# A change to a kernel

A Trainium2 kernel in Tile for eight cores. Each change is traced through the code before it is run; then its result is given, and at the end why.

## The inputs

From the reference program:

~~~python
D_MODEL = 1024
BATCH = 1
SEQ = 1024
DEPTH = 1
ATT_HEADS = 4
ATT_HEAD_DIM = 128
ATT_WIDTH = ATT_HEADS * ATT_HEAD_DIM
IDX_HEADS = 8
IDX_DIM = 64
TOPK_MAX = 256
Q_BLOCK = 128
GLA_HEADS = 4
GLA_DK = 64
GLA_DV = 128
GLA_WIDTH = GLA_HEADS * GLA_DV
GLA_GATE_RANK = 16
GLA_TAU = 16.0
GLA_CHUNK = 64
D_MIX = ATT_WIDTH + GLA_WIDTH
D_FF = ((8 * D_MODEL + 2) // 3 + 255) // 256 * 256
N_MOD = 6
NORM_EPS = 1e-6
IN_SPLITS = (ATT_WIDTH, ATT_WIDTH, ATT_WIDTH,
             IDX_HEADS * IDX_DIM, IDX_DIM, IDX_HEADS,
             GLA_HEADS * GLA_DK, GLA_HEADS * GLA_DK,
             GLA_WIDTH, GLA_WIDTH, GLA_GATE_RANK)
D_IN = sum(IN_SPLITS)
kernel_name = 'hymba_dsa_gla_adaln_block'
_drawn_inputs = setup_float32
def setup_float32(seed: int = 0) -> dict:
    key = jax.random.key(0)
    ks = jax.random.split(key, 16)
    def nrm(k, shape, scale):
        return jax.random.normal(k, shape, jnp.float32) * scale
    return {
        'x': nrm(ks[0], (BATCH, SEQ, D_MODEL), 1.0),
        'c': nrm(ks[1], (BATCH, D_MODEL), 1.0),
        'w_mod': nrm(ks[2], (DEPTH, D_MODEL, N_MOD * D_MODEL), D_MODEL ** -0.5),
        'b_mod': nrm(ks[3], (DEPTH, N_MOD * D_MODEL), 0.02),
        'norm1_g': 1.0 + nrm(ks[4], (DEPTH, D_MODEL), 0.02),
        'w_in': nrm(ks[5], (DEPTH, D_MODEL, D_IN), D_MODEL ** -0.5),
        'w_gate2': nrm(ks[6], (DEPTH, GLA_GATE_RANK, GLA_HEADS * GLA_DK), GLA_GATE_RANK ** -0.5),
        'b_gate2': nrm(ks[7], (DEPTH, GLA_HEADS * GLA_DK), 0.02),
        'att_out_g': 1.0 + nrm(ks[8], (DEPTH, ATT_WIDTH), 0.02),
        'gla_out_g': 1.0 + nrm(ks[9], (DEPTH, GLA_DV), 0.02),
        'w_out': nrm(ks[10], (DEPTH, D_MIX, D_MODEL), D_MIX ** -0.5),
        'norm2_g': 1.0 + nrm(ks[11], (DEPTH, D_MODEL), 0.02),
        'w_gate_up': nrm(ks[12], (DEPTH, D_MODEL, 2 * D_FF), D_MODEL ** -0.5),
        'w_down': nrm(ks[13], (DEPTH, D_FF, D_MODEL), D_FF ** -0.5),
        'final_g': 1.0 + nrm(ks[14], (D_MODEL,), 0.02),
    }
def setup_float32(seed=0):
    import zlib
    import numpy as np
    out = dict(_drawn_inputs(seed))
    spreads = {}
    factors = {'b_gate2': 8.0, 'att_out_g': 7.739, 'gla_out_g': 7.802, 'norm2_g': 4.763, 'final_g': 2.906}
    for name, (base, spread) in spreads.items():
        noise = np.random.default_rng([zlib.crc32(name.encode()), seed]).standard_normal(out[name].shape)
        drawn = base * np.exp(spread * noise) if base else spread * noise
        out[name] = jnp.asarray(drawn.astype(out[name].dtype))
    for name, factor in factors.items():
        out[name] = (out[name] * factor).astype(out[name].dtype)
    return out
def setup_inputs():
    return {k: jnp.asarray(v).astype(jnp.bfloat16) for k, v in setup_float32(0).items()}
~~~

## The kernel

This version passes the check below. Parts that the changes do not touch are left out, as marked.

~~~python
import numpy as np
import concourse.bass as bass
from concourse import mybir
BF = mybir.dt.bfloat16
F32 = mybir.dt.float32
F32R = mybir.dt.float32r
AF = mybir.ActivationFunctionType
OP = mybir.AluOpType
ET = mybir.EngineType
G = [list(range(8))]
EPS = 1e-6
NROUND = 5
NW = 11
# ... lines 14 to 32 left out
def _const_table():
    i = np.arange(128)
    same = (i[:, None] // 64) == (i[None, :] // 64)
    tri = ((i[:, None] <= i[None, :]) & same).astype(np.float32)
    mid = (i // 64) * 64 + 31
    dmat = tri - ((i[:, None] <= mid[None, :]) & same).astype(np.float32)
    low = (i[None, :] <= i[:, None]).astype(np.float32)
    sel = np.zeros((128, 8), np.float32)
    sel[0:32, 0] = 1.0
    sel[64:96, 1] = 1.0
    sel[0:64, 2] = 1.0
    sel[96:128, 3] = 1.0
    sel[32:128, 4] = 1.0
    sel[32:64, 5] = 1.0
    sel[:, 6] = 1.0
# ... lines 48 to 52 left out
    return np.concatenate([tri, dmat, low, sel, rnd], axis=1)
def kernel(tc, ins, outs):
    nc = tc.nc
    out = outs[0]
    V, S, T, P, SY = nc.vector, nc.scalar, nc.tensor, nc.gpsimd, nc.sync
# ... lines 58 to 62 left out
    with tc.manual_schedule(engines={ET.PE, ET.DVE, ET.Activation, ET.SP}), \
            tc.sbuf_pool(name="sb", bufs=1) as sb, tc.psum_pool(name="ps", bufs=1) as ps:
        def big():
            return ps.tile([128, 1024], F32, name="big", tag="big", bufs=2)
        def sm(shape=(128, 512), dt=F32):
            return ps.tile(list(shape), dt, name="sm", tag="sm", bufs=2)
        def jk():
            return sb.tile([128, 1024], BF, name="junk", tag="junk", bufs=2)
        def wait_for(dma, gate):
            tc.add_manual_dep(dma.ins, gate.ins.name, mybir.DependencyInfo(mybir.DependencyClass.Sync, mybir.DependencyReason.DATA), reason="queue order")
        def allgather(dst, src, stream, gate=False):
            with tc.collective(replica_groups=G, shared_outs=[dst], sems=1, stream=stream) as cc:
                (recv,) = cc.sems
                inc = cc.remote_dma_broadcast_einops(dst, src, remote_sem=recv, repeat="R p f -> S p R f")
                if gate:
                    gt_ = sb.tile([1, 1], F32, name="gate", tag="gate", bufs=2)
                    g = tc.keep_in_program_order(P.memset(gt_[:], 0.0))
                cc.wait_inc(recv, inc, acquire=[dst])
            return g if gate else None
        def rsq(o, v, scale=1.0, bias=None):
            l = sb.tile([128, o.shape[-1]], F32, name="ln", tag=f"ln{o.shape[-1]}", bufs=2)
            S.activation(l[:], v, AF.Ln, scale=scale, bias=0.0 if bias is None else bias)
            S.activation(o, l[:], AF.Exp, scale=-0.5)
        epsc = sb.tile([128, 1], F32, name="epsc")
        P.memset(epsc[:], EPS)
        c80 = sb.tile([128, 1], F32, name="c80")
        P.memset(c80[:], 80.0)
        pid = nc.sync.partition_id()
        x = sb.tile([128, 1024], BF, name="x", tag="x")
        S.dma_start(out=x[:], in_=ins["x"][0])
        identf = sb.tile([128, 128], F32, name="identf")
        S.dma_start(out=identf[:], in_=itab[:, :])
        NV = 77
        cv = sb.tile([8, 128], BF, name="cv")
        S.dma_start(out=cv[:], in_=ins["c"][0].rearrange("(b p) -> b p", p=128))
        S.preload_act_table_set("natural_log_exp_and_others")
        vecs = sb.tile([NV, 128], BF, name="vecs")
        P.memset(vecs[0:8, :], 0.0)
        S.dma_start(out=vecs[8:56, :], in_=ins["b_mod"][0].rearrange("(b p) -> b p", p=128))
        S.dma_start(out=vecs[56:64, :], in_=ins["norm1_g"][0].rearrange("(b p) -> b p", p=128))
        wm1 = sb.tile([128, 8, 256], BF, name="wm1", tag="w", bufs=NW)
        wmod = ins["w_mod"][0].rearrange("(k p) n -> p k n", p=128)
        for k in range(0, 8, 4):
            SY.dma_start(out=wm1[:, k:k + 4, :], in_=wmod[:, k:k + 4, bass.ds(pid * 256, 256)])
        win = ins["w_in"][0].rearrange("(k p) n -> p k n", p=128)
        wi = sb.tile([128, 8, 584], BF, name="wi", tag="kTa")
        for k in range(0, 8, 2):
            SY.dma_start(out=wi[:, k:k + 2, :], in_=win[:, k:k + 2, 1536:2120])
        cst = sb.tile([128, CW], F32, name="cst")
        pt = sb.tile([128, 24], F32, name="pt")
        def wload(src, k, n, ks, eng=SY, gate=None):
            t = sb.tile([128, 4096], BF, name="wc", tag="w", bufs=NW)[:, 0:k * n].rearrange("p (k n) -> p k n", k=k)
            for a in range(0, k, ks):
                d = eng.dma_start(out=t[:, a:a + ks, :], in_=src[:, a:a + ks, :])
                if gate is not None and a == 0:
                    wait_for(d, gate)
            return t
        identb = sb.tile([128, 128], BF, name="identb")
        V.tensor_copy(identb[:], identf[:])
# ... lines 122 to 128 stand in the diff
        tri = cst[:, 0:128]
        dmat = cst[:, 128:256]
        low = cst[:, 256:384]
        sel = cst[:, 384:392]
        rnd = cst[:, 392:392 + 3 * NROUND + 11]
        def warm(n):
            p = big()
            for _ in range(n):
                T.matmul(p[:, 0:512], lhsT=identb[:], rhs=x[:, 0:512], start=True, stop=True)
        c_p = sm((128, 8), BF)
        T.transpose(c_p[:], cv[:], identb[0:8, 0:8])
# ... lines 140 to 153 stand in the diff
        V.tensor_copy(chl[:, :, 0], scf[:])
        V.tensor_tensor(chl[:, :, 1], scf[:], chl[:, :, 0], op=OP.subtract)
        r1 = sb.tile([128, 1], F32, name="r1")
        rsq(r1[:], ss1[:], 1.0 / 1024, epsc[:])
        def mod_gemv(wt, nb, name, gate=False):
            p = ps.tile([128, nb, 2], F32, name="mp", tag="acc") if gate else sm((128, nb, 2))
# ... lines 160 to 165 left out
            V.tensor_tensor(o[:], ph[:], p[:, :, 1], op=OP.add)
# ... lines 167 to 171 left out
        V.tensor_scalar(drf[:], identf[:], r1[:], None, op0=OP.mult)
        drh = sb.tile([128, 2, 128], BF, name="drh")
        V.tensor_copy(drh[:, 0, :], drf[:])
        V.tensor_tensor(drh[:, 1, :], drf[:], drh[:, 0, :], op=OP.subtract)
        warm(3)
        xt_p = [sm(), sm()]
# ... lines 178 to 184 stand in the diff
        SY.dma_start(out=vecs[72:76, :], in_=ins["att_out_g"][0].rearrange("(b p) -> b p", p=128))
        SY.dma_start(out=vecs[76:77, :], in_=ins["gla_out_g"][0:1, :])
        wlr = sb.tile([128, 8, 16], BF, name="wlr")
        wait_for(SY.dma_start(out=wlr[:], in_=win[:, :, 3656:3672]), gate1)
        wg2 = sb.tile([16, 256], BF, name="wg2")
        SY.dma_start(out=wg2[:], in_=ins["w_gate2"][0])
        bg2 = sb.tile([1, 256], BF, name="bg2")
        SY.dma_start(out=bg2[:], in_=ins["b_gate2"][0:1, :])
# ... lines 193 to 205 stand in the diff
        V.tensor_tensor(A1[:], m1f[:, 8:16], vt[:, 16:24], op=OP.add)
        V.scalar_tensor_tensor(A1[:], A1[:], 1.0, vt[:, 56:64], op0=OP.add, op1=OP.mult)
        V.tensor_tensor(sh1[:], m1f[:, 0:8], vt[:, 8:16], op=OP.add)
        hf = sb.tile([128, 8, 128], F32, name="hf", tag="fB")
        hh = sb.tile([128, 8, 128], BF, name="hh", tag="hh")
        hl = sb.tile([128, 8, 128], BF, name="hl", tag="hl")
        for k in range(4):
            S.activation(hf[:, k, :], xt_p[0][:, k * 128:(k + 1) * 128], AF.Identity, scale=A1[:, k:k + 1], bias=sh1[:, k:k + 1])
        for k in range(4, 8):
            V.tensor_scalar(hf[:, k, :], xt_p[1][:, (k - 4) * 128:(k - 3) * 128], A1[:, k:k + 1], sh1[:, k:k + 1], op0=OP.mult, op1=OP.add)
        S.copy(hh[:, 0:4, :], hf[:, 0:4, :])
        V.tensor_copy(hh[:, 4:8, :], hf[:, 4:8, :])
        for s_ in (slice(4, 8), slice(0, 4)):
# ... lines 219 to 224 stand in the diff
            T.matmul(ki_p, lhsT=wk2[:, k].rearrange("p a b -> p (a b)"), rhs=HX[u][:, k, :], start=(n == 0), stop=(n == 15))
        ki = sb.tile([128, 128], F32R, name="ki")
        V.tensor_copy(ki[:], ki_p)
        kia = sb.tile([128, 8, 128], F32R, name="kia", tag="kia")
        gate2 = allgather(kia[:], ki[:], "ki", True)
        for n, (u, k) in enumerate(KO):
            T.matmul(wx_p, lhsT=HX[u][:, k, :], rhs=wi[:, k, 576:584], start=(n == 0), stop=(n == 15))
        wx = sb.tile([128, 8], F32, name="wx")
        V.tensor_copy(wx[:], wx_p)
        qi_p = [sm(), sm()]
        for t in range(4):
            for n, (u, k) in enumerate(KO):
                T.matmul(qi_p[t // 2][:, (t % 2) * 128:(t % 2 + 1) * 128], lhsT=wi[:, k, t * 128:(t + 1) * 128], rhs=HX[u][:, k, :], start=(n == 0), stop=(n == 15))
# ... lines 238 to 243 stand in the diff
                src = qi_p[t2][b0, 0:256].rearrange("p (t i) -> p t i", t=2)
                if t2:
# ... lines 246 to 269 stand in the diff
        wgus = ins["w_gate_up"][0].rearrange("(k p) n -> p k n", p=128)
        wgu = []
        for h in range(0, 2816, 512):
            w = min(512, 2816 - h)
            wgu.append([wload(wgus[:, :, o + h:o + h + w], 8, w, 2) for o in (0, 2816)])
        fg = sb.tile([128, 1024], BF, name="fg")
        SY.dma_start(out=fg[:], in_=ins["final_g"][:].unsqueeze(0).to_broadcast([128, 1024]))
        wds = ins["w_down"][0].rearrange("(k p) n -> p k n", p=128)
        wd = [wload(wds[:, k:min(k + 4, 22), :], min(4, 22 - k), 1024, 1) for k in range(0, 22, 4)]
        def proj_t(w, n_):
            p = sm()
# ... lines 281 to 284 left out
        def proj(w, n_):
            p = sm((128, n_))
            for k in range(8):
                T.matmul(p[:], lhsT=hh[:, k, :], rhs=w[:, k, 0:n_], start=(k == 0), stop=(k == 7))
            return p
        def vt2():
            v2_p = sm((128, NV - 64), BF)
# ... lines 292 to 298 stand in the diff
            p = sm((16, 128))
# ... lines 300 to 305 stand in the diff
            T.matmul(z[:], lhsT=onesb[0:1, :], rhs=bg2[:], start=False, stop=True)
            z_p.append(z)
        def gate_a3():
            S.activation(az[:], z_p[0][:], AF.Abs)
# ... lines 310 to 333 stand in the diff
            S.activation(ee[:, :, 0:6], gb["e"][:, :, 0:6], AF.Exp, scale=-1.0 / 16)
            S.activation(kvs[:, 128:130], gb["e"][:, :, 6], AF.Copy, scale=-1.0 / 16)
        qe = sb.tile([128, 256], BF, name="qe")
        ke = sb.tile([128, 256], BF, name="ke")
        def proj_into(p, w):
            for k in range(8):
                T.matmul(p, lhsT=hh[:, k, :], rhs=w[:, k, :], start=(k == 0), stop=(k == 7))
        def proj_t_into(p, w):
            for t in range(4):
                for k in range(8):
# ... lines 344 to 351 stand in the diff
            p = big()
            pj["k"], pj["v"] = p[:, 0:512], p[:, 512:1024]
            proj_t_into(pj["k"], w_k)
            proj_into(pj["v"], w_v)
        def proj_c():
            p = big()
            pj["q"], pj["go"] = p[:, 0:512], p[:, 512:1024]
            proj_t_into(pj["q"], w_q)
            proj_into(pj["go"], w_go)
        def gla_qk():
            gq_p = pj["gqk"]
            V.scalar_tensor_tensor(qe[:], gq_p[:, 0:256], 0.125, ep[:], op0=OP.mult, op1=OP.mult)
            V.tensor_tensor(ke[:], gq_p[:, 256:512], en[:], op=OP.mult)
        gv = sb.tile([128, 512], BF, name="gv")
        kt = sb.tile([128, 2, 128], BF, name="kt")
        sx = sb.tile([128, 2, 128], F32, name="sx")
        tmpu = sb.tile([128, 2, 128], F32, name="tmpu")
        kva = sb.tile([128, 8, 130], F32, name="kva")
        def gla_v():
            S.copy(gv[:], pj["gv"])
        us = []
        t3 = sb.tile([128, 2, 128], F32, name="t3")
        def gla_u():
            for c in range(2):
                u_p = sm((128, 2, 128))
                for t in range(2):
                    for h2 in range(2):
                        T.matmul(u_p[h2 * 64:(h2 + 1) * 64, t, :], lhsT=ke[c * 64:(c + 1) * 64, t * 128 + h2 * 64:t * 128 + (h2 + 1) * 64], rhs=gv[c * 64:(c + 1) * 64, t * 256 + h2 * 128:t * 256 + (h2 + 1) * 128], start=True, stop=True)
                us.append(u_p)
        def gla_s1():
            for t in range(2):
                S.activation(tmpu[:, t, :], us[0][:, t, :], AF.Copy, scale=ee[:, t, 4:5])
                S.activation(t3[:, t, :], us[1][:, t, :], AF.Copy, scale=ee[:, t, 3:4])
            P.tensor_tensor(kvs[:, 0:128].bitcast(BF).rearrange("p (t v) -> p t v", t=2), tmpu[:], t3[:], op=OP.add)
            allgather(kva[:], kvs[:], "kv")
        def gla_s2():
            for t in range(2):
                S.activation(sx[:, t, :], us[0][:, t, :], AF.Copy, scale=ee[:, t, 5:6])
        def gla_tr():
            t_p = sm((128, 512), BF)
            for t in range(2):
                T.transpose(t_p[:, t * 128:(t + 1) * 128], qe[:, t * 128:(t + 1) * 128], identb[:])
                T.transpose(t_p[:, 256 + t * 128:256 + (t + 1) * 128], ke[:, t * 128:(t + 1) * 128], identb[:])
            S.copy(kt[:].rearrange("p a b -> p (a b)"), t_p[:, 256:512])
            for h2 in range(2):
                for c in range(2):
                    S.copy(qz[64 * h2:64 * h2 + 64, c, h2::2, c * 64:(c + 1) * 64],
                           t_p[64 * h2:64 * h2 + 64, 0:256].rearrange("p (t i) -> p t i", t=2)[:, :, c * 64:(c + 1) * 64])
        at = sb.tile([128, 4, 128], BF, name="at")
        def gla_at():
            at_p = sm()
# ... lines 403 to 405 left out
            V.tensor_tensor(at[:], at_p[:].rearrange("p (h i) -> p h i", h=4), tri.unsqueeze(1).to_broadcast([128, 4, 128]), op=OP.mult)
        sg = sb.tile([128, 512], BF, name="sg")
        eg = sb.tile([128, 512], F32, name="eg")
        def gla_go1():
            S.activation(eg[:], pj["go"], AF.Relu, bias=c80[:])
        def gla_go2():
            S.activation(eg[:], eg[:], AF.Exp, scale=-1.0, bias=c80[:])
        def gla_go3():
            S.activation(eg[:], eg[:], AF.Ln, bias=1.0)
        def gla_go4():
            S.activation(eg[:], eg[:], AF.Exp, scale=-1.0)
        def gla_go5():
            V.tensor_tensor(sg[:], pj["go"], eg[:], op=OP.mult)
# ... lines 419 to 423 left out
        def att_k():
            S.copy(kT[:], pj["k"])
            allgather(kTa[:], kT[:], "k")
        def att_v():
            S.copy(vv[:], pj["v"])
            allgather(va[:], vv[:], "v")
        def att_q():
            S.copy(qT[:], pj["q"])
        md = sb.tile([128, 32], F32, name="md")
        A2 = sb.tile([128, 8], F32, name="A2")
# ... lines 434 to 456 stand in the diff
            bsv = kva[:, :, 128:130]
            ga = sb.tile([128, 2, 16], F32, name="ga")
            gc = sb.tile([128, 2, 16], F32, name="gc")
            P.memset(ga[:], 0.0)
            P.memset(gc[:], 0.0)
            for t in range(2):
                P.tensor_tensor(ga[:, t, 0:8], bsv[:, :, t], pt[:, 8:16], op=OP.mult)
            P.tensor_tensor(gc[:, :, 0:8], ga[:, :, 0:8], ga[:, :, 1:9], op=OP.add)
            P.tensor_tensor(ga[:, :, 0:8], gc[:, :, 0:8], gc[:, :, 2:10], op=OP.add)
            P.tensor_tensor(gc[:, :, 0:8], ga[:, :, 0:8], ga[:, :, 4:12], op=OP.add)
            gx = sb.tile([128, 2, 8], F32, name="gx")
            S.activation(gx[:], gc[:, :, 1:9], AF.Exp)
            P.tensor_tensor(gae[:], gx[:], pt[:, 8:16].unsqueeze(1).to_broadcast([128, 2, 8]), op=OP.mult)
            for j in range(7):
                km = sb.tile([128, 2, 128], F32, name="km", tag="km", bufs=2) if j else st
                P.tensor_tensor(km[:], kva[:, j, 0:128].bitcast(BF).rearrange("p (t v) -> p t v", t=2), gae[:, :, j:j + 1].to_broadcast([128, 2, 128]), op=OP.mult)
                if j:
                    P.tensor_tensor(st[:], st[:], km[:], op=OP.add)
        base = sb.tile([128, 1024], F32, name="base", tag="base")
        s0 = sb.tile([128, 2, 128], BF, name="s0")
        s1 = sb.tile([128, 2, 128], BF, name="s1")
        go_ = {}
        grs = sb.tile([128, 4], F32, name="grs")
        def gla_out_a():
            for t in range(2):
# ... lines 482 to 488 stand in the diff
                T.matmul(oh, lhsT=qz[:, 0, h, :], rhs=s0[:, h // 2, :], start=False, stop=False)
                T.matmul(oh, lhsT=qz[:, 1, h, :], rhs=s1[:, h // 2, :], start=False, stop=True)
            gss = sb.tile([128, 4], F32, name="gss")
            for h in range(4):
# ... lines 493 to 503 stand in the diff
            glT = sb.tile([128, 512], BF, name="glT")
            S.activation(glT[:], gt_p[:], AF.Copy, scale=vt[:, 76:77])
            mx_p = big()
            for j in range(2):
                for k in range(4):
                    T.matmul(mx_p[:, j * 512:(j + 1) * 512], lhsT=glT[:, k * 128:(k + 1) * 128], rhs=wo_g[:, k, j * 512:(j + 1) * 512], start=(k == 0), stop=(k == 3))
            V.tensor_tensor(base[:], mx_p[:], g1r[:], op=OP.mult)
            P.tensor_tensor(base[:], base[:], x[:], op=OP.add)
        gate_a()
        acc = ps.tile([128, 1024], F32, name="acc", tag="acc")
        kif = kia[:].rearrange("p r f -> p (r f)")
        rls = []
        def accum(h):
            for j in range(2):
                T.matmul(acc[:, j * 512:(j + 1) * 512], lhsT=dw[:, h, :], rhs=rls[h][:, j * 512:(j + 1) * 512], start=(h == 0), stop=(h == 7))
        for h in range(8):
            if h % 3 == 2:
                sps = [sm(), sm()]
                sps = [sps[0][:], sps[1][:]]
            else:
                s_p = big()
                sps = [s_p[:, 0:512], s_p[:, 512:1024]]
            for j in range(2):
                T.matmul(sps[j], lhsT=qiz[:, h, :], rhs=kif[:, j * 512:(j + 1) * 512], start=True, stop=True)
# ... lines 528 to 531 left out
            rl = sb.tile([128, 1024], F32R, name="rl", tag="lm", bufs=3)
            parts = [(rl[:, j * 512:(j + 1) * 512], sps[j]) for j in range(2)] if h % 3 == 2 else [(rl[:], s_p[:])]
            for o_, i_ in parts:
                if h % 2:
                    V.tensor_scalar(o_, i_, 0.0, None, op0=OP.max)
                else:
                    S.activation(o_, i_, AF.Relu)
# ... lines 539 to 551 stand in the diff
        ssq = sb.tile([128, 1], F32, name="ssq")
        S.activation(jk()[:], scz[:], AF.Square, accum_out=ssq[:])
        mean = sb.tile([128, 1], F32, name="mean")
        V.tensor_scalar(mean[:], ssum[:], pt[:, 1:2], None, op0=OP.mult)
        nm2 = sb.tile([128, 1], F32, name="nm2")
        V.scalar_tensor_tensor(nm2[:], mean[:], -1.0, mean[:], op0=OP.mult, op1=OP.mult)
        gate_b1()
        var = sb.tile([128, 1], F32, name="var")
        V.scalar_tensor_tensor(var[:], ssq[:], pt[:, 1:2], nm2[:], op0=OP.mult, op1=OP.add)
        V.tensor_scalar(var[:], var[:], 1e-20, None, op0=OP.max)
# ... lines 562 to 568 stand in the diff
        V.scalar_tensor_tensor(nb[:], mean[:], iw[:], pt[:, 3:4], op0=OP.mult, op1=OP.add)
        dl = 4.0 ** -NROUND
        nbh = sb.tile([128, 1], F32, name="nbh")
        V.tensor_scalar(nbh[:], nb[:], dl + 0.001, None, op0=OP.add)
        zf = sb.tile([128, 1024], F32, name="zf", tag="kia")
        V.scalar_tensor_tensor(zf[:], scz[:], iw[:], cmb[:], op0=OP.mult, op1=OP.add)
        zn = sb.tile([128, 1024], BF, name="zn", tag="pp", bufs=2)
        V.tensor_scalar(zn[:], zf[:], nb[:], -1.0, op0=OP.subtract, op1=OP.mult)
        tau = sb.tile([128, 3], F32, name="tau", tag="tau", bufs=2)
        V.tensor_scalar(tau[:], rnd[:, 0:3], 0.5, None, op0=OP.add)
# ... lines 579 to 591 stand in the diff
            mm = sb.tile([128, 1], F32, name="mm", tag="mm", bufs=2)
            jm = sb.tile([128, 3], F32, name="jm", tag="jm", bufs=2)
            if j + 1 < NROUND:
                bs = sb.tile([128, 3], F32, name="bs", tag="bs", bufs=2)
                V.tensor_scalar(bs[:], rnd[:, 3 * (j + 1):3 * (j + 2)], L[:], None, op0=OP.add)
            V.scalar_tensor_tensor(jm[:], cnt[:], 1.0, rnd[:, 3 * NROUND:3 * NROUND + 3], op0=OP.mult, op1=OP.is_ge, accum_out=mm[:])
            if j + 1 < NROUND:
                tau = sb.tile([128, 3], F32, name="tau", tag="tau", bufs=2)
                V.scalar_tensor_tensor(tau[:], mm[:].to_broadcast([128, 3]), -d, bs[:], op0=OP.mult, op1=OP.add)
# ... lines 601 to 607 stand in the diff
        gt = sb.tile([128, 1024], BF, name="gt", tag="junk", bufs=2)
# ... lines 609 to 621 stand in the diff
        thr = sb.tile([128, 1], F32, name="thr")
        V.scalar_tensor_tensor(j8[:], rnd[:, 3 * NROUND + 3:3 * NROUND + 11], ix[:], m8[:], op0=OP.is_equal, op1=OP.mult, accum_out=thr[:])
# ... lines 624 to 632 stand in the diff
            l_p = big()
# ... lines 634 to 652 stand in the diff
        osq = sb.tile([128, 512], BF, name="osq")
        def out_h(h):
            hs = slice(h * 128, (h + 1) * 128)
# ... lines 656 to 691 stand in the diff
        rho = sb.tile([128, 1], F32, name="rho")
        rsq(rho[:], as_p[:], 1.0 / 512, epsc[:])
        ma_p = big()
        x1 = sb.tile([128, 1024], F32, name="x1", tag="fB")
        xs = sb.tile([128, 2], F32, name="xs")
        for j in range(2):
            js = slice(j * 512, (j + 1) * 512)
            for k in range(4):
                T.matmul(ma_p[:, js], lhsT=oT[:, k, :], rhs=wo_a[:, k, js], start=(k == 0), stop=(k == 3))
# ... lines 701 to 706 stand in the diff
        rsq(r2[:], v2[:], 1.0 / 1024, epsc[:])
        S.preload_act_table_set("silu_and_others")
        xn2 = sb.tile([128, 1024], BF, name="xn2", tag="hl")
        h2 = sb.tile([128, 8, 128], BF, name="h2", tag="hh")
        for q in range(2):
            qs = slice(q * 512, (q + 1) * 512)
            V.tensor_scalar(xn2[:, qs], x1[:, qs], r2[:], None, op0=OP.mult)
            h_p = sm((128, 512), BF)
            for k in range(4):
                T.transpose(h_p[:, k * 128:(k + 1) * 128], xn2[:, (4 * q + k) * 128:(4 * q + k + 1) * 128], identb[:])
            for k in range(4):
                kk = 4 * q + k
                if q:
# ... lines 720 to 725 stand in the diff
            g_p = big()
            for u_ in range(2):
                for f in range(nf):
                    for k in range(8):
                        T.matmul(g_p[:, u_ * 512 + f * 128:u_ * 512 + (f + 1) * 128], lhsT=wgu[f0 // 4][u_][:, k, f * 128:(f + 1) * 128], rhs=h2[:, k, :], start=(k == 0), stop=(k == 7))
            sl = sb.tile([128, 512], BF, name="sl", tag="sl", bufs=2)
            S.activation(sl[:, 0:nf * 128], g_p[:, 0:nf * 128], AF.Silu)
            V.tensor_tensor(actT[:, f0:f0 + nf, :].rearrange("p a b -> p (a b)"), g_p[:, 512:512 + nf * 128], sl[:, 0:nf * 128], op=OP.mult)
        S.preload_act_table_set("natural_log_exp_and_others")
        y_p = ps.tile([128, 1024], F32, name="y_p", tag="acc")
# ... lines 736 to 743 left out
        for j in range(2):
# ... lines 745 to 747 left out
            V.tensor_tensor(x2[:, js], y_p[:, js], g2r[:, js], op=OP.mult)
            V.tensor_tensor(x2[:, js], x2[:, js], x1[:, js], op=OP.add)
            S.activation(jk()[:, 0:512], x2[:, js], AF.Square, accum_out=fs[:, j:j + 1])
        v3 = sb.tile([128, 1], F32, name="v3")
        V.tensor_tensor(v3[:], fs[:, 0:1], fs[:, 1:2], op=OP.add)
        r3 = sb.tile([128, 1], F32, name="r3")
        rsq(r3[:], v3[:], 1.0 / 1024, epsc[:])
        yo = sb.tile([128, 1024], BF, name="yo", tag="cmb")
# ... lines 756 to 759 left out
        for j in range(2):
            js = slice(j * 512, (j + 1) * 512)
            ya = sb.tile([128, 8, 512], BF, name="ya", tag="w", bufs=NW)
            allgather(ya[:], yo[:, js], f"y{j}")
            SY.dma_start(out=o3[:, 0:4, js], in_=ya[:, 0:4, :])
            S.dma_start(out=o3[:, 4:8, js], in_=ya[:, 4:8, :])
~~~

## The check

Each version is built for the chip and then run in the instruction-level simulator with its race detector on. The run must end, and the outputs must be finite and agree with the reference within bounds. A version can fail by a data race, a semaphore race, a deadlock, NaN or inf, wrong values, a read of memory that it has not written, or a refusal by the build. The simulator fills memory that was never written with NaN and refuses most reads of bytes that still belong to an earlier tile. Tile gives a tile its slot at its first write; tiles of one tag take their slots in the order in which the code first writes them, while other ready work may be reordered; a deadlock over slots is found when the kernel is built.

## Change 1, to the kernel above

~~~diff
--- before.py
+++ after.py
@@ -122,7 +122,7 @@
         onesb = sb.tile([128, 128], BF, name="onesb")
         P.memset(onesb[:], 1.0)
         qiz = sb.tile([128, 8, 128], F32R, name="qiz", tag="fA")
-        V.memset(qiz[:].bitcast(F32), 0.0)
+        P.memset(qiz[:].bitcast(F32), 0.0)
         qz = sb.tile([128, 2, 4, 128], BF, name="qz")
         P.memset(qz[:], 0.0)
         st = sb.tile([128, 2, 128], F32, name="st")
@@ -140,14 +140,13 @@
         warm(5)
         cf = sb.tile([128, 8], F32, name="cf")
         V.tensor_copy(cf[:], c_p[:])
-        c_ = sb.tile([128, 8], F32, name="c_")
-        V.tensor_scalar(c_[:], cf[:], -80.0, None, op0=OP.max)
         ec = sb.tile([128, 8], F32, name="ec")
-        S.activation(ec[:], c_[:], AF.Exp, scale=-1.0)
+        S.activation(ec[:], c_p[:], AF.Relu, bias=c80[:])
+        S.activation(ec[:], ec[:], AF.Exp, scale=-1.0, bias=c80[:])
+        S.activation(ec[:], ec[:], AF.Ln, bias=1.0)
+        S.activation(ec[:], ec[:], AF.Exp, scale=-1.0)
         ss1 = sb.tile([128, 1], F32, name="ss1")
         S.activation(jk()[:], x[:], AF.Square, accum_out=ss1[:])
-        V.tensor_scalar(ec[:], ec[:], 1.0, None, op0=OP.add)
-        V.reciprocal(ec[:], ec[:])
         scf = sb.tile([128, 8], F32, name="scf")
         V.tensor_tensor(scf[:], cf[:], ec[:], op=OP.mult)
         chl = sb.tile([128, 8, 2], BF, name="chl")
@@ -178,7 +177,11 @@
         for k in range(8):
             for u in range(2):
                 T.matmul(xt_p[k // 4][:, (k % 4) * 128:(k % 4 + 1) * 128], lhsT=x[:, k * 128:(k + 1) * 128], rhs=drh[:, u, :], start=(u == 0), stop=(u == 1))
-        warm(4)
+        vt = sb.tile([128, NV], F32, name="vt")
+        vt_p = ps.tile([128, 64], BF, name="vtp", tag="acc")
+        T.transpose(vt_p[:], vecs[0:64, :], identb[0:64, 0:64])
+        V.tensor_copy(vt[:, 0:64], vt_p[:])
+        warm(14)
         SY.dma_start(out=cst[:], in_=ctab[:, :])
         d = SY.dma_start(out=pt[:], in_=ptab[bass.ds(pid * 128, 128), :])
         SY.dma_start(out=vecs[64:72, :], in_=ins["norm2_g"][0].rearrange("(b p) -> b p", p=128))
@@ -193,13 +196,6 @@
         w_gqk = sb.tile([128, 4096], BF, name="wc", tag="w", bufs=NW)[:].rearrange("p (k n) -> p k n", k=8)
         for k in range(0, 4, 2):
             SY.dma_start(out=w_gqk[:, k:k + 2, :], in_=win[:, k:k + 2, 2120:2632])
-        vt = sb.tile([128, NV], F32, name="vt")
-        vt_p = ps.tile([128, 64], BF, name="vtp", tag="acc")
-        T.transpose(vt_p[:], vecs[0:64, :], identb[0:64, 0:64])
-        V.tensor_copy(vt[:, 0:64], vt_p[:])
-        wk2 = sb.tile([128, 8, 2, 64], BF, name="wk2", tag="pp", bufs=2)
-        V.tensor_copy(wk2[:, 0:4], wi[:, 0:4, 512:576].unsqueeze(2).to_broadcast([128, 4, 2, 64]))
-        V.tensor_copy(wk2[:, 4:8], wi[:, 4:8, 512:576].unsqueeze(2).to_broadcast([128, 4, 2, 64]))
         m1f = m1[:].rearrange("p r b -> p (r b)")
         sh1 = sb.tile([128, 8], F32, name="sh1")
         A1 = sb.tile([128, 8], F32, name="A1")
@@ -219,6 +215,9 @@
             V.tensor_tensor(hl[:, s_, :], hf[:, s_, :], hh[:, s_, :], op=OP.subtract)
         KO = [(u, k) for k0 in (4, 0) for u in (0, 1) for k in range(k0, k0 + 4)]
         HX = (hh, hl)
+        wk2 = sb.tile([128, 8, 2, 64], BF, name="wk2", tag="pp", bufs=2)
+        V.tensor_copy(wk2[:, 0:4], wi[:, 0:4, 512:576].unsqueeze(2).to_broadcast([128, 4, 2, 64]))
+        V.tensor_copy(wk2[:, 4:8], wi[:, 4:8, 512:576].unsqueeze(2).to_broadcast([128, 4, 2, 64]))
         pa = big()
         ki_p, wx_p, lr_p = pa[:, 0:128], pa[:, 512:520], pa[0:16, 640:768]
         for n, (u, k) in enumerate(KO):
@@ -238,6 +237,12 @@
         dw = sb.tile([128, 8, 128], F32R, name="dw", tag="fB")
         for h in range(8):
             V.tensor_scalar(dw[:, h, :], identf[:], wx[:, h:h + 1], None, op0=OP.mult)
+        m01 = sb.tile([128, 8, 128], BF, name="m01", tag="pp", bufs=2)
+        for j in range(8):
+            V.tensor_scalar(m01[:, j, :], low, pt[:, 16 + j:17 + j], pt[:, 8 + j:9 + j], op0=OP.mult, op1=OP.add)
+        m01 = m01[:].rearrange("p a b -> p (a b)")
+        cmb = sb.tile([128, 1024], BF, name="cmb", tag="cmb")
+        V.tensor_scalar(cmb[:], m01, 1e30, -1e30, op0=OP.mult, op1=OP.add)
         for t2 in range(2):
             for d in range(2):
                 b0 = slice(64 * d, 64 * d + 64)
@@ -246,24 +251,18 @@
                     V.tensor_copy(qiz[b0, 4 + d::2, :], src)
                 else:
                     S.copy(qiz[b0, d:4:2, :], src)
-        m01 = sb.tile([128, 8, 128], BF, name="m01", tag="pp", bufs=2)
-        for j in range(8):
-            V.tensor_scalar(m01[:, j, :], low, pt[:, 16 + j:17 + j], pt[:, 8 + j:9 + j], op0=OP.mult, op1=OP.add)
-        m01 = m01[:].rearrange("p a b -> p (a b)")
-        cmb = sb.tile([128, 1024], BF, name="cmb", tag="cmb")
-        V.tensor_scalar(cmb[:], m01, 1e30, -1e30, op0=OP.mult, op1=OP.add)
         for k in range(4, 8, 2):
             d = SY.dma_start(out=w_gqk[:, k:k + 2, :], in_=win[:, k:k + 2, 2120:2632])
             if k == 4:
                 wait_for(d, gate2)
         w_gv = wload(win[:, :, 2632:3144], 8, 512, 2)
+        wm2 = sb.tile([128, 8, 512], BF, name="wm2", tag="w", bufs=NW)
+        for k in range(0, 8, 2):
+            SY.dma_start(out=wm2[:, k:k + 2, :], in_=wmod[:, k:k + 2, bass.ds(pid * 512 + 2048, 512)])
         w_k = wload(win[:, :, 512:1024], 8, 512, 2)
         w_v = wload(win[:, :, 1024:1536], 8, 512, 2)
         w_q = wload(win[:, :, 0:512], 8, 512, 2)
         w_go = wload(win[:, :, 3144:3656], 8, 512, 2)
-        wm2 = sb.tile([128, 8, 512], BF, name="wm2", tag="w", bufs=NW)
-        for k in range(0, 8, 2):
-            SY.dma_start(out=wm2[:, k:k + 2, :], in_=wmod[:, k:k + 2, bass.ds(pid * 512 + 2048, 512)])
         wout = ins["w_out"][0].rearrange("(k p) n -> p k n", p=128)
         wo_g = wload(wout[:, 4:8, :], 4, 1024, 1)
         wo_a = wload(wout[:, 0:4, :], 4, 1024, 1)
@@ -292,7 +291,9 @@
             T.transpose(v2_p[:], vecs[64:NV, :], identb[64:NV, 64:NV])
             S.copy(vt[:, 64:NV], v2_p[:])
         az = sb.tile([128, 256], F32, name="az")
-        rz = sb.tile([128, 256], F32, name="rz")
+        azr = sb.tile([128, 256], F32R, name="azr")
+        rz = sb.tile([128, 256], F32R, name="rz")
+        dmr = sb.tile([128, 136], F32R, name="dmr")
         glr = sb.tile([16, 128], BF, name="glr")
         z_p = []
         def gate_a():
@@ -300,6 +301,9 @@
             for k in range(8):
                 T.matmul(p[:], lhsT=wlr[:, k, :], rhs=hh[:, k, :], start=(k == 0), stop=(k == 7))
             S.copy(glr[:], p[:])
+        def gate_a0():
+            S.copy(dmr[:, 0:128], dmat)
+            S.copy(dmr[:, 128:136], sel)
         def gate_a2():
             z = sm((128, 256))
             T.matmul(z[:], lhsT=glr[:], rhs=wg2[:], start=True, stop=False)
@@ -310,24 +314,25 @@
             S.activation(rz[:], z_p[0][:], AF.Relu, scale=-1.0)
         def gate_a4():
             S.activation(az[:], az[:], AF.Exp, scale=-1.0)
-            S.activation(az[:], az[:], AF.Ln, bias=1.0)
+            S.activation(azr[:], az[:], AF.Ln, bias=1.0)
         ep = sb.tile([128, 256], F32, name="ep")
         en = sb.tile([128, 256], F32, name="en")
         ee = sb.tile([128, 2, 8], F32, name="ee")
         kvs = sb.tile([128, 130], F32, name="kvs")
         gb = {}
         def gate_b():
-            d_p = sm((128, 256))
-            T.matmul(d_p[:], lhsT=dmat, rhs=rz[:], start=True, stop=False)
-            T.matmul(d_p[:], lhsT=dmat, rhs=az[:], start=False, stop=True)
-            ex_p = sm((128, 2, 8))
+            p_ = big()
+            d_p = p_[:, 0:256]
+            T.matmul(d_p, lhsT=dmr[:, 0:128], rhs=rz[:], start=True, stop=False)
+            T.matmul(d_p, lhsT=dmr[:, 0:128], rhs=azr[:], start=False, stop=True)
+            ex_p = p_[:, 512:528].rearrange("p (t e) -> p t e", t=2)
             for t in range(2):
-                T.matmul(ex_p[:, t, :], lhsT=rz[:, t * 128:(t + 1) * 128], rhs=sel, start=True, stop=False)
-                T.matmul(ex_p[:, t, :], lhsT=az[:, t * 128:(t + 1) * 128], rhs=sel, start=False, stop=True)
+                T.matmul(ex_p[:, t, :], lhsT=rz[:, t * 128:(t + 1) * 128], rhs=dmr[:, 128:136], start=True, stop=False)
+                T.matmul(ex_p[:, t, :], lhsT=azr[:, t * 128:(t + 1) * 128], rhs=dmr[:, 128:136], start=False, stop=True)
             gb["d"], gb["e"] = d_p, ex_p
         dd = sb.tile([128, 256], F32, name="dd")
         def gate_b1():
-            V.tensor_scalar(dd[:], gb["d"][:], 960.0, -960.0, op0=OP.min, op1=OP.max)
+            V.tensor_scalar(dd[:], gb["d"], 960.0, -960.0, op0=OP.min, op1=OP.max)
         def gate_b2():
             S.activation(ep[:], dd[:], AF.Exp, scale=-1.0 / 16)
             S.activation(en[:], dd[:], AF.Exp, scale=1.0 / 16)
@@ -344,8 +349,7 @@
                     T.matmul(p[:, t * 128:(t + 1) * 128], lhsT=w[:, k, t * 128:(t + 1) * 128], rhs=hh[:, k, :], start=(k == 0), stop=(k == 7))
         pj = {}
         def proj_a():
-            p = big()
-            pj["gqk"], pj["gv"] = p[:, 0:512], p[:, 512:1024]
+            pj["gqk"], pj["gv"] = sm()[:], sm()[:]
             proj_into(pj["gqk"], w_gqk)
             proj_into(pj["gv"], w_gv)
         def proj_b():
@@ -434,23 +438,20 @@
         m2_ = []
         def mod2_a():
             m2_.append(mod_gemv(wm2, 4, "m2")[0])
-        dga_ = []
         def mod2_b():
             V.tensor_tensor(md[:], m2_[0][:].rearrange("p r b -> p (r b)"), vt[:, 24:56], op=OP.add)
             V.scalar_tensor_tensor(A2[:], md[:, 16:24], 1.0, vt[:, 64:72], op0=OP.add, op1=OP.mult)
-            dga = sb.tile([128, 2, 8, 128], BF, name="dga", tag="fA")
-            dga_.append(dga)
-            for g, c0 in enumerate((0, 24)):
-                for k in range(8):
-                    S.activation(dga[:, g, k, :], identb[:], AF.Copy, scale=md[:, c0 + k:c0 + k + 1])
+        dga = sb.tile([128, 8, 128], BF, name="dga")
+        def mod2_d(g):
+            for k in range(8):
+                S.activation(dga[:, k, :], identb[:], AF.Copy, scale=md[:, 24 * g + k:24 * g + k + 1])
         g1r = sb.tile([128, 1024], BF, name="g1r")
         g2r = sb.tile([128, 1024], BF, name="g2r")
-        def mod2_c():
-            for g, gr in enumerate((g1r, g2r)):
-                g_p = big()
-                for j in range(2):
-                    T.matmul(g_p[:, j * 512:(j + 1) * 512], lhsT=onesb[:], rhs=dga_[0][:, g, 4 * j:4 * j + 4, :].rearrange("p a b -> p (a b)"), start=True, stop=True)
-                S.copy(gr[:], g_p[:])
+        def mod2_c(g):
+            for j in range(2):
+                g_p = sm()
+                T.matmul(g_p[:], lhsT=onesb[:], rhs=dga[:, 4 * j:4 * j + 4, :].rearrange("p a b -> p (a b)"), start=True, stop=True)
+                S.copy((g1r, g2r)[g][:, j * 512:(j + 1) * 512], g_p[:])
         gae = sb.tile([128, 2, 8], F32, name="gae")
         kml = []
         def gla_prefix():
@@ -482,7 +483,7 @@
                 S.activation(s0[:, t, :], st[:, t, :], AF.Copy, scale=ee[:, t, 0:1])
                 V.scalar_tensor_tensor(sx[:, t, :], st[:, t, :], ee[:, t, 2:3], sx[:, t, :], op0=OP.mult, op1=OP.add)
                 S.activation(s1[:, t, :], sx[:, t, :], AF.Copy, scale=ee[:, t, 1:2])
-            o_p = sm()
+            o_p = oo_p[:, 512:1024]
             for h in range(4):
                 oh = o_p[:, h * 128:(h + 1) * 128]
                 T.matmul(oh, lhsT=at[:, h, :], rhs=gv[:, h * 128:(h + 1) * 128], start=True, stop=False)
@@ -493,11 +494,12 @@
                 S.activation(jk()[:, 0:128], o_p[:, h * 128:(h + 1) * 128], AF.Square, accum_out=gss[:, h:h + 1])
             rsq(grs[:], gss[:], 1.0 / 128, epsc[:])
             go_["o"] = o_p
+        gl = sb.tile([128, 512], BF, name="gl")
         def gla_out_b():
             o_p = go_['o']
-            gl = sb.tile([128, 512], BF, name="gl")
             for h in range(4):
                 V.scalar_tensor_tensor(gl[:, h * 128:(h + 1) * 128], o_p[:, h * 128:(h + 1) * 128], grs[:, h:h + 1], sg[:, h * 128:(h + 1) * 128], op0=OP.mult, op1=OP.mult)
+        def gla_out_c():
             gt_p = sm((128, 512), BF)
             for h in range(4):
                 T.transpose(gt_p[:, h * 128:(h + 1) * 128], gl[:, h * 128:(h + 1) * 128], identb[:])
@@ -539,13 +541,13 @@
             rls.append(rl)
             if h == 1:
                 gate_a3()
+                gate_a0()
             if h == 4:
                 gate_a4()
         accum(6)
         accum(7)
         gate_b()
         proj_a()
-        proj_b()
         scz = sb.tile([128, 1024], F32, name="scz", tag="fA")
         ssum = sb.tile([128, 1], F32, name="ssum")
         V.scalar_tensor_tensor(scz[:], acc[:], 1.0, m01, op0=OP.mult, op1=OP.mult, accum_out=ssum[:])
@@ -562,7 +564,6 @@
         rs = sb.tile([128, 1], F32, name="rs")
         rsq(rs[:], var[:])
         gate_b2()
-        gla_v()
         iw = sb.tile([128, 1], F32, name="iw")
         V.tensor_tensor(iw[:], rs[:], pt[:, 2:3], op=OP.mult)
         nb = sb.tile([128, 1], F32, name="nb")
@@ -579,13 +580,18 @@
         L = sb.tile([128, 1], F32, name="L", tag="L", bufs=2)
         V.memset(L[:], 0.5)
         gla_qk()
-        gla_u()
         jz = sb.tile([128, 1024], BF, name="jz", tag="jz", bufs=2)
         jz2 = sb.tile([128, 1024], BF, name="jz2", tag="jz", bufs=2)
-        fill = {0: [gla_s1], 1: [att_k, att_v, proj_c], 2: [gla_s2, gla_tr, gla_at, vt2], 3: [att_q, gla_go1, gla_prefix], 4: [gla_go2, mod2_a]}
+        fill = {1: [gla_s1], 2: [att_k, gla_tr, gla_at], 3: [att_v, vt2, gla_s2, gla_prefix], 4: [att_q, gla_go1]}
         for j in range(NROUND):
             cnt = sb.tile([128, 3], F32, name="cnt", tag="cnt", bufs=2)
             S.activation(jz2[:], zn[:], AF.Sign, scale=-1.0, bias=tau[:, 2:3], accum_out=cnt[:, 2:3])
+            if j == 0:
+                gla_v()
+                gla_u()
+                mod2_a()
+                proj_b()
+                proj_c()
             for i in range(2):
                 V.tensor_scalar(jz[:], zn[:], tau[:, i:i + 1], None, op0=OP.is_le, op1=OP.add, accum_out=cnt[:, i:i + 1])
             d = 4.0 ** -(j + 1)
@@ -601,7 +607,7 @@
             Ln = sb.tile([128, 1], F32, name="L", tag="L", bufs=2)
             V.scalar_tensor_tensor(Ln[:], mm[:], -d, L[:], op0=OP.mult, op1=OP.add)
             L = Ln
-            for f in fill[j]:
+            for f in fill.get(j, ()):
                 f()
         hi = sb.tile([128, 1], F32, name="hi")
         V.tensor_tensor(hi[:], nbh[:], L[:], op=OP.subtract)
@@ -609,13 +615,16 @@
         V.tensor_scalar(gt[:], zf[:], hi[:], None, op0=OP.is_gt)
         cg = sb.tile([128, 1], F32, name="cg")
         S.activation(jk()[:], gt[:], AF.Copy, accum_out=cg[:])
+        gla_go2()
         ym = sb.tile([128, 1024], F32, name="ym", tag="fA")
         V.scalar_tensor_tensor(ym[:], gt[:], -1e35, zf[:], op0=OP.mult, op1=OP.add)
         ix = sb.tile([128, 1], F32, name="ix")
         m8 = sb.tile([128, 8], F32, name="m8")
         V.max(m8[:], ym[:])
+        mod2_b()
         gla_go3()
         gla_go4()
+        mod2_d(0)
         V.tensor_scalar(ix[:], cg[:], -1.0, 255.0, op0=OP.mult, op1=OP.add)
         V.tensor_scalar(ix[:], ix[:], 0.0, 7.0, op0=OP.max, op1=OP.min)
         j8 = sb.tile([128, 8], F32, name="j8")
@@ -624,9 +633,9 @@
         V.tensor_scalar(thr[:], thr[:], pt[:, 4:5], -1e29, op0=OP.min, op1=OP.max)
         mb = sb.tile([128, 1024], BF, name="mb", tag="cmb")
         V.tensor_scalar(mb[:], zf[:], thr[:], -1e30, op0=OP.is_lt, op1=OP.mult)
-        gla_go5()
         SCL = 128.0 ** -0.5
-        oT_p = ps.tile([128, 512], F32, name="oT_p", tag="acc")
+        oo_p = ps.tile([128, 1024], F32, name="oo_p", tag="acc")
+        oT_p = oo_p[:, 0:512]
         lps = {}
         pes, dgs = {}, {}
         def logits(h):
@@ -634,19 +643,30 @@
             for j in range(2):
                 T.matmul(l_p[:, j * 512:(j + 1) * 512], lhsT=qT[:, h * 128:(h + 1) * 128], rhs=kTa[:, 4 * j:4 * j + 4, h * 128:(h + 1) * 128], start=True, stop=True)
             lps[h] = l_p
-        pTs = {}
-        def trans(h):
-            pT = sb.tile([128, 1024], BF, name="pT", tag="pp", bufs=2)
+        pTs, tps = {}, {}
+        def soft_a(h):
+            lm = sb.tile([128, 1024], F32, name="lm", tag="lm", bufs=3)
+            mx = sb.tile([128, 1], F32, name="mx", tag="mx", bufs=2)
+            V.tensor_tensor_reduce(lm[:], lps[h][:], mb[:], 1.0, -3e38, op0=OP.add, op1=OP.max, accum_out=mx[:])
+            nmx = sb.tile([128, 1], F32, name="nmx", tag="nmx", bufs=2)
+            V.tensor_scalar(nmx[:], mx[:], -SCL, None, op0=OP.mult)
+            pe = sb.tile([128, 1024], BF, name="pe", tag="jz", bufs=2)
+            lsum = sb.tile([128, 1], F32, name="lsum", tag="lsum", bufs=2)
+            S.activation(pe[:], lm[:], AF.Exp, scale=SCL, bias=nmx[:], accum_out=lsum[:])
+            pes[h] = pe, lsum
+        def soft_b(h):
+            pe, lsum = pes[h]
+            V.reciprocal(lsum[:], lsum[:])
+            dg2 = sb.tile([128, 128], BF, name="dg2", tag="dg2", bufs=2)
+            V.tensor_scalar(dg2[:], identf[:], lsum[:], None, op0=OP.mult)
+            pTs[h] = sb.tile([128, 1024], BF, name="pT", tag="pp", bufs=2)
+            tps[h] = [sm(), sm()]
             for q in range(2):
-                t_p = sm()
                 for j in range(4):
-                    T.matmul(t_p[:, j * 128:(j + 1) * 128], lhsT=pes[h][:, (4 * q + j) * 128:(4 * q + j + 1) * 128], rhs=dgs[h][:], start=True, stop=True)
-                if q:
-                    V.tensor_copy(pT[:, q * 512:(q + 1) * 512], t_p[:])
-                else:
-                    S.copy(pT[:, q * 512:(q + 1) * 512], t_p[:])
-            pTs[h] = pT
-        def pv(h):
+                    T.matmul(tps[h][q][:, j * 128:(j + 1) * 128], lhsT=pe[:, (4 * q + j) * 128:(4 * q + j + 1) * 128], rhs=dg2[:], start=True, stop=True)
+        def soft_c(h):
+            S.copy(pTs[h][:, 0:512], tps[h][0][:])
+            V.tensor_copy(pTs[h][:, 512:1024], tps[h][1][:])
             for j in range(8):
                 T.matmul(oT_p[:, h * 128:(h + 1) * 128], lhsT=va[:, j, h * 128:(h + 1) * 128], rhs=pTs[h][:, j * 128:(j + 1) * 128], start=(j == 0), stop=(j == 7))
         oT = sb.tile([128, 4, 128], BF, name="oT")
@@ -656,36 +676,28 @@
             S.activation(osq[:, hs], oT_p[:, hs], AF.Square)
             S.activation(oT[:, h, :], oT_p[:, hs], AF.Copy, scale=vt[:, 72 + h:73 + h])
         logits(0)
+        logits(1)
+        soft_a(0)
+        gla_go5()
+        soft_a(1)
+        soft_b(0)
+        logits(2)
+        mod2_c(0)
+        soft_c(0)
+        soft_a(2)
+        soft_b(1)
+        logits(3)
+        gla_out_a()
+        soft_c(1)
+        soft_a(3)
+        soft_b(2)
+        gla_out_b()
+        soft_c(2)
+        gla_out_c()
+        soft_b(3)
+        soft_c(3)
         for h in range(4):
-            if h < 3:
-                logits(h + 1)
-            lm = sb.tile([128, 1024], F32, name="lm", tag="lm", bufs=3)
-            mx = sb.tile([128, 1], F32, name="mx", tag="mx", bufs=2)
-            V.tensor_tensor_reduce(lm[:], lps[h][:], mb[:], 1.0, -3e38, op0=OP.add, op1=OP.max, accum_out=mx[:])
-            nmx = sb.tile([128, 1], F32, name="nmx", tag="nmx", bufs=2)
-            V.tensor_scalar(nmx[:], mx[:], -SCL, None, op0=OP.mult)
-            pe = sb.tile([128, 1024], BF, name="pe", tag="jz", bufs=2)
-            lsum = sb.tile([128, 1], F32, name="lsum", tag="lsum", bufs=2)
-            S.activation(pe[:], lm[:], AF.Exp, scale=SCL, bias=nmx[:], accum_out=lsum[:])
-            if h:
-                trans(h - 1)
-                pv(h - 1)
-            if h == 0:
-                mod2_b()
-            V.reciprocal(lsum[:], lsum[:])
-            dg2 = sb.tile([128, 128], BF, name="dg2", tag="dg2", bufs=2)
-            V.tensor_scalar(dg2[:], identf[:], lsum[:], None, op0=OP.mult)
-            pes[h], dgs[h] = pe, dg2
-            if h == 1:
-                gla_out_a()
-            if h == 2:
-                mod2_c()
-                gla_out_b()
-        trans(3)
-        for h in range(3):
             out_h(h)
-        pv(3)
-        out_h(3)
         as_p = sm((128, 1))
         for h in range(4):
             T.matmul(as_p[:], lhsT=osq[:, h * 128:(h + 1) * 128], rhs=onesb[:, 0:1], start=(h == 0), stop=(h == 3))
@@ -701,6 +713,9 @@
             V.tensor_tensor(x1[:, js], ma_p[:, js], g1r[:, js], op=OP.mult)
             V.scalar_tensor_tensor(x1[:, js], x1[:, js], rho[:], base[:, js], op0=OP.mult, op1=OP.add)
             S.activation(jk()[:, 0:512], x1[:, js], AF.Square, accum_out=xs[:, j:j + 1])
+        wp = ps.tile([128, 1024], F32, name="wp", tag="acc")
+        for _ in range(10):
+            T.matmul(wp[:, 0:512], lhsT=identb[:], rhs=x[:, 0:512], start=True, stop=True)
         v2 = sb.tile([128, 1], F32, name="v2")
         V.tensor_tensor(v2[:], xs[:, 0:1], xs[:, 1:2], op=OP.add)
         r2 = sb.tile([128, 1], F32, name="r2")
@@ -720,6 +735,8 @@
                     V.tensor_scalar(h2[:, kk, :], h_p[:, k * 128:(k + 1) * 128], A2[:, kk:kk + 1], md[:, 8 + kk:9 + kk], op0=OP.mult, op1=OP.add)
                 else:
                     S.activation(h2[:, kk, :], h_p[:, k * 128:(k + 1) * 128], AF.Identity, scale=A2[:, kk:kk + 1], bias=md[:, 8 + kk:9 + kk])
+        mod2_d(1)
+        mod2_c(1)
         actT = sb.tile([128, 22, 128], BF, name="actT", tag="va")
         for f0 in range(0, 22, 4):
             nf = min(4, 22 - f0)
~~~

### Trace

1. Hunks in the diff's order.
 - `qiz` (tag fA) memset moves from DVE to Pool.
 - `ec` sigmoid becomes Relu/Exp/Ln/Exp on ScalarE, reading PSUM `c_p`; `c_` is gone.
 - `vt`, `vt_p` (PSUM tag acc) move earlier; `warm(4)` becomes `warm(14)` (tag big).
 - `wk2` (tag pp) moves after `hh`/`hl`; `m01`/`cmb` move before the `qiz` copies.
 - `wm2` load (tag w) moves ahead of `w_k`.
 - Gate operands become F32R: `azr`, `rz`, `dmr`; `gate_a0` is new.
 - `gate_b` uses one `big` in place of two `sm`; `proj_a` uses two `sm` in place of one `big`.
 - `dga` is halved and gets its own tag; `mod2_d(g)`, `mod2_c(g)` are split; `g_p` there becomes `sm`.
 - `o_p` becomes columns 512:1024 of `oo_p` (tag acc); `gla_out_c` is split off; `gl` is hoisted.
 - `proj_b`, `gla_v`, `gla_u`, `mod2_a`, `proj_c` move into the `j == 0` trip; the fill table changes.
 - Attention becomes `soft_a/b/c`; `wp` on acc and ten matmuls are added; `mod2_d(1)`, `mod2_c(1)` come before the feed-forward.

2. Is the new sigmoid right? Relu(c+80), then exp(80 - that), equals exp(-max(c,-80)); ln(1+e), then exp(-ln), is 1/(1+e). At c = -80, e is about 5.5e34, finite in fp32. `c80` and the Ln/Exp set are present earlier. The values hold.

3. Does Pool's memset of `qiz` precede the `S.copy` and `V.tensor_copy` writes into it? Same tile, different engines, so Tile records the write-after-write dependency and semaphores it. SBUF only, so Pool may do it. Closed by tile tracking.

4. `vt_p` earlier: it reads `vecs[0:64]`, all written by the Pool memset of 0:8 and the ScalarE DMAs of 8:56 and 56:64, issued above. `vt[:, 0:64]` is written before `A1` reads `vt[:, 16:24]`. The acc slot was last `mp` of the gated GEMV, whose readers stand earlier. Nothing circular shows.

5. Tag w: wm1, w_gqk, w_gv, wm2, w_k, w_v, w_q, w_go, wo_g, wo_a make ten, the first `wgu` eleven; the twelfth reuses a released slot. `wm2` is in place before `mod2_a`. Tag pp goes wk2, m01, zn, pT in the same order as before.

6. New F32R operands: `rz`, `azr` and `dmr` are written as F32R by ScalarE, and both operands of each matmul are F32R. `dmr` is written at h == 1, before `gate_b`. In `gate_b`, `d_p` is bank 0 and `ex_p` bank 1 of the `big` tile. Each `ex_p[:, t, :]` group closes before the next start clears that bank's bits; the Trainium skill's PSUM page says the clear spares the data.

7. SBUF growth: `azr` 1024, `dmr` 544, `dga` 2048 bytes, less 32 for `c_`: about 3.6 KB. Adding the tiles printed gives roughly 205,000 bytes with the eleven 8192-byte w slots, against about 208 KiB; some tiles are in omitted lines, so the total cannot be closed.

8. Tag sm has bufs=2, one bank each. Who holds the two slots around trip j = 0? `proj_a` takes both: `pj["gqk"], pj["gv"] = sm()[:], sm()[:]`. `gla_qk` on DVE reads gqk before the loop; `gla_v` does `S.copy(gv[:], pj["gv"])` at j == 0. Both slots can then pass on. No trouble yet.

9. `gla_u` comes next and writes two more: for c = 0 and c = 1, `u_p = sm((128, 2, 128))`, 1024 bytes per partition, a bank each. So us[0] and us[1] occupy both sm slots. Their readers: `gla_s1` reads us[0] and us[1] on ScalarE; `gla_s2` reads us[0]. By the new table `fill = {1: [gla_s1], 2: [...], 3: [att_v, vt2, gla_s2, ...]`, us[1] is free after the fill of j = 1, us[0] after the fill of j = 3.

10. Directly after `gla_u()` stands `mod2_a()`, that is `mod_gemv(wm2, 4, "m2")` with gate False, so `p = ... sm((128, nb, 2))`. This is a third sm tile. Can it get a slot? Only when `gla_s1` has read us[1]. Formerly `gla_s1` was in fill[0], `gla_s2` in fill[2] and `mod2_a` in fill[4], so both u tiles were done.

11. Does anything in `mod_gemv` block an engine that `gla_s1` depends on? The printed line `V.tensor_tensor(o[:], ph[:], p[:, :, 1], op=OP.add)` is on DVE and reads this third tile. PE, DVE and Activation are under `manual_schedule`, so their order is the code's. In trip 0 DVE has this add before `V.tensor_scalar(jz[:], ... accum_out=cnt[:, i:i + 1])` for i = 0, 1, and before the `tau` of round 1.

12. ScalarE by hand: trip 0 has Sign, then the `gv` copy; trip 1 has Sign with `bias=tau[:, 2:3]`, and only afterwards, in that trip's fill, `gla_s1`. Round 1's `tau` is `V.scalar_tensor_tensor(tau[:], mm[:]...)` at the end of DVE's trip 0. Hence: GEMV matmuls on PE wait for us[1]'s slot; that waits for `gla_s1`; that waits on ScalarE behind Sign of j = 1; that waits for `tau` on DVE; that waits behind the add reading the GEMV's PSUM. The ring is closed.

13. Could another slot or reorder break the ring? The tag has only two slots, and us[0] is released later still. ScalarE is in the manual set, so `gla_s1` cannot pass Sign. Even without the DVE leg, PE would stand at the GEMV. Lines 160 to 165 are omitted, but neither the sm request nor the DVE add is among them.

14. Remaining places, briefly. In attention, soft_b's two sm tiles are drained by soft_c before the next pair; mod2_c(0) sits between soft_b(0) and soft_c(0) and asks for an sm slot while tps[0] is to hold two. Its PE matmuls wait for the soft_c(0) copies, while ScalarE has mod2_c's copy ahead of soft_c's: a second ring of the same kind, later in the code.

15. Weighing: the values, writers and operands checked raise no earlier fault, and the space sum stays open. The sm ring at j = 0 is certain on every schedule, and slot cycles are found when the kernel is built. The forecast is a deadlock over the sm slots.

Verdict before the run: it deadlocks (chance of passing: 4 in 100).

### Result

The version deadlocked.

~~~text
concourse.bass_interp.DeadlockException: Deadlock detected!
Tile sm_742 (needed by I-743, InstMatmult from kernel.py::161) is waiting for a slot of tag 'sm' (without tag= or offset=, a tile's tag is its name) of pool 'ps' (bufs=2); all of that tag's slots are held by sm_732, sm_737.
Tile wc_477 (needed by I-478, InstDMACopy from kernel.py::116) is waiting for a slot of tag 'w' of pool 'sb' (bufs=11); all of that tag's slots are held by wc_427, wc_432, wc_437, wc_442, wc_447, wc_452, wc_457, wc_462, wc_467, wc_472, wm2_422.
If the tiles on a line above must be live at the same time, raise bufs= for their tag or give some of them another tag.
Core 0, ins I-479, InstDMACopy from kernel.py::116 deadlocked waiting for instruction I-478, InstDMACopy from kernel.py::116 to start in instruction I-479
Core 0, ins I-480, InstDMACopy from kernel.py::116 deadlocked waiting for instruction I-479, InstDMACopy from kernel.py::116 to start in instruction I-480
Core 0, ins I-486, InstDMACopy from kernel.py::116 deadlocked waiting for instruction I-485, InstDMACopy from kernels/tile_own_e
~~~

## Trying a fix

Steps 8 to 13 found this: `sm_742`, needed by I-743 in `mod_gemv`, waits while `sm_732` and `sm_737`, the two `u_p` tiles, hold both `sm` slots. The `wc_477` wait follows, as `wm2_422` stays held. `mod2_a` must precede `gla_u`; step 14's slip is mended by `mod2_c(0)` after `soft_c(0)`.

~~~diff
--- before.py
+++ after.py
@@ -589,6 +589,6 @@
             if j == 0:
                 gla_v()
+                mod2_a()
                 gla_u()
-                mod2_a()
                 proj_b()
                 proj_c()
@@ -683,6 +683,6 @@
         soft_b(0)
         logits(2)
+        soft_c(0)
         mod2_c(0)
-        soft_c(0)
         soft_a(2)
         soft_b(1)
~~~

The GEMV tile takes a slot freed by `gla_qk` or `gla_v`, and its DVE reads in trip 0 need nothing from `gla_s1`, so the second `u_p` follows. Until `gla_s2`, one slot serves `t_p`, `at_p` and `v2_p` in turn, each drained first. In attention each pair is drained before the next request. No tile or byte is added; the F32R gate matmuls, the open SBUF total and the left-out lines of `mod_gemv` remain risks, but passing is likelier. Chance of passing: 76 in 100.

The patched version passed the check.

The run confirms that the `sm` ring is gone; the patched version was not run on a chip. The first edit cures the fault, but `gla_u` now waits on PE behind the GEMV and the `wm2` load.

"`mod2_a` must precede `gla_u`" is too strong: by the printed code, following `gla_s1` in `fill[1]` would also do, though no run tried it. "step 14's slip is mended" is false: there was none, so that swap is unneeded order, and no run tested it alone.

## Why change 1 failed

The deciding rule comes from the message and the code: tag `sm` has `bufs=2`, and under `manual_schedule` a third tile must not be asked for ahead of the read that frees a slot, where that read waits on the asker's own result.

Before the change `gla_s1` stood in `fill[0]`, `gla_s2` in `fill[2]` and `mod2_a` in `fill[4]`, so both `u_p` tiles were free by then.

On a chip. The build stops while the instructions are being ordered, so no program exists and nothing reaches a chip.

The trace in hindsight. The forecast was right, by the real cause. Steps 9 to 12 decided it.

Step 14 is false: "a second ring of the same kind". `tps[0][1]` is drained on DVE by `V.tensor_copy(pTs[h][:, 512:1024], tps[h][1][:])`, which waits for nothing that stands on ScalarE behind `mod2_c`'s copies. That frees one slot for the first `g_p`, and its copy frees it for the second.

Step 13 overstates in "Even without the DVE leg, PE would stand at the GEMV": without that add, and unless the left-out lines 160 to 165 read the tile on ScalarE or DVE, `tau` and then `gla_s1` would run and free `us[1]`, so PE would only wait a while.

The pass of the patched version settles step 7's open space total, since the patch adds no SBUF. Step 4's order of `acc` tiles and step 7's sum rested on left-out lines.

To carry over. When fill work is moved between rounds of a manually scheduled loop, list for each tag whose slots are shared, in PSUM or SBUF, which live tiles hold its slots and which engine's later instruction frees each. Then check whether that instruction waits, directly or through any engine's queue, on the new request.
